# Transformer layer: state-space and attention mixing, then Strassen-type gated feed-forward

A Trainium2 kernel in Tile, and a series of changes to it. Each change is traced through the code, then its result is given.

The kernel normalises the input, computes state-space and attention heads as generators stepped between weight chunks, projects the mixed result, and then runs a gated feed-forward part. Most matrix products use hi and lo parts of each operand, three products per term, summed in PSUM. The feed-forward part is a list `items` of seven products P1 to P7 per group; for each item TensorE runs its matmuls and `step_slot(k)` then runs `events[k]`, `split_lo`, `after[k]` and `split`. Gated pairs are summed in the one-slot tile `gt`, stored to the DRAM tiles `gd`, and loaded back by `b_load` and split by `b_split` for three down passes. Tile derives the semaphores and slot waits from the accesses; the kernel opens `tc.manual_schedule()`, and the traces take each engine's work in the order in which the code issues it.

## The inputs

The reference program's inputs, by name, type and shape:

~~~text
x: float32 [1, 512, 2048]
norm1_w: float32 [1, 2048]
w_in: float32 [1, 2048, 5648]
q_norm_w: float32 [1, 128]
k_norm_w: float32 [1, 128]
ssm_conv_w: float32 [1, 4, 1536]
ssm_conv_b: float32 [1, 1536]
dt_bias: float32 [1, 16]
a_log: float32 [1, 16]
d_skip: float32 [1, 16]
ssm_norm_w: float32 [1, 1024]
w_out: float32 [1, 2048, 2048]
norm2_w: float32 [1, 2048]
w_up: float32 [1, 2048, 11264]
ffn_conv_w: float32 [1, 3, 11264]
ffn_conv_b: float32 [1, 11264]
w_down: float32 [1, 5632, 2048]
~~~

## The kernel

This version passes the check below. Parts that the changes do not touch are left out, as marked.

~~~python
import math
from contextlib import ExitStack
import concourse.bass as bass
import concourse.tile as tile
from concourse import mybir
from concourse._compat import with_exitstack
import concourse._compat as _compat
def _warn_once_fixed(msg, *args, **kwargs):
    kwargs.pop("level", None)
    pass
_compat.warn_once_per_call_stack = _warn_once_fixed
_compat.log.warn_once_per_call_stack = _warn_once_fixed
try:
    import concourse.bass as _b
    _b.log.warn_once_per_call_stack = _warn_once_fixed
except Exception:
    pass
F32 = mybir.dt.float32
F32R = mybir.dt.float32r
BF = mybir.dt.bfloat16
AF = mybir.ActivationFunctionType
OP = mybir.AluOpType
AX = mybir.AxisListType
D = 2048
S = 512
NK = D // 128
DH = 128
NH = 8
FF = 5632
NF = FF // 128
EPS = 1e-6
NEG = -1e30
# ... lines 33 to 37 left out
NPC = _n
_PC["fcw"], _PC["fcb"], NPF = 0, 264, 352
OT = [x for j in range(8) for x in (j, j + 8)]
PASSES = [(0, 7), (7, 8), (15, 7)]
KT1, KT3, K11, KT2, K21, K22, KT4 = range(7)
PLACE = [4, 5, 0, 6, 2, 3, 7]
KIND = {"P5": KT1, "P7": KT3, "P1": K11, "P6": KT2, "P2": K21, "P3": K22, "P4": KT4}
def plan():
    L = []
    def fm(c0):
        L.extend(("fm", c0, h) for h in range(2))
    XB = 4096
# ... lines 50 to 52 left out
    def pair(p):
        h = 2 * p
        L.extend(("kv", p, k) for k in range(0, NK, 2))
        fm(h * DH), fm(h * DH + DH)
# ... lines 57 to 63 left out
OK_ORDER = [8, 9, 10, 11, 0, 1, 2, 3, 4, 5, 12, 13, 14, 15, 6, 7]
def layout(x, norm1_w, w_in, q_norm_w, k_norm_w, ssm_conv_w, ssm_conv_b, dt_bias, a_log,
# ... lines 66 to 69 left out
    W = w_in[0].reshape(NK, 128, -1)
    def pack(blk):
        return blk.transpose(1, 0, 2).reshape(128, -1)
# ... lines 73 to 93 left out
    wu = c(Wu.transpose(4, 3, 0, 2, 1, 5).reshape(-1, 128, 1024))
    Wd = w_down[0].reshape(NF // 2, 2, 128, NK // 2, 2, 128)
    wds = [Wd[f:f + n].transpose(3, 4, 1, 2, 0, 5).reshape(NK // 2, 4, 128, n * 128) for f, n in PASSES]
    pp = np.zeros((128, NPC), x.dtype)
    pf = np.zeros((128, NPF), x.dtype)
    def put(name, arr, pp=pp):
        pp[:, _PC[name]:_PC[name] + arr.shape[1]] = arr
# ... lines 101 to 112 left out
class Paced:
    def __init__(self, eng, key, clk):
        self.eng, self.key, self.clk = eng, key, clk
# ... lines 116 to 132 left out
    def __getattr__(self, name):
        fn = getattr(self.eng, name)
        def call(out, *args, **kw):
            c = self.clk
            t = c[self.key]
            if c["last"][0] != self.key and self.key != "pe":
                t = max(t, c["last"][1])
            c[self.key] = t + self.cost(name, out, args)
            if self.key != "pe":
                for x in (*args, *kw.values()):
                    n = getattr(getattr(x, "tensor", None), "name", None)
                    if n in c["sm"]:
                        c["sm"][n] = c[self.key]
            c["last"] = (self.key, c[self.key])
            return fn(out, *args, **kw)
        return call
@with_exitstack
def body(ctx, tc, xT, wi, wz, wo, wu, wd0, wd1, wd2, pp, pf, outT, dbg={}):
    nc = tc.nc
    clk = {"pe": 0.0, "act": 0.0, "dve": 0.0, "pool": 0.0, "last": ("pe", 0.0), "sm": {}}
    V, A_, T, G = (Paced(e, k, clk) for e, k in
                   ((nc.vector, "dve"), (nc.scalar, "act"), (nc.tensor, "pe"), (nc.gpsimd, "pool")))
    spaces = iter(range(100))
    consts = ctx.enter_context(tc.tile_pool(name="consts", bufs=1))
    pstack = ExitStack()
    psum = pstack.enter_context(tc.tile_pool(name="psum", bufs=4, space=bass.MemoryType.PSUM))
    dram = ctx.enter_context(tc.tile_pool(name="scratch", bufs=1, space=bass.MemoryType.DRAM))
    ab, cw, work, pre = ExitStack(), ExitStack(), ExitStack(), ExitStack()
    wpool = ab.enter_context(tc.tile_pool(name="w", bufs=3))
    def space(pool, n):
        pool.tile([128, n // 4], F32, name="space%d" % next(spaces), bufs=1)
    abp = ab.enter_context(tc.tile_pool(name="ab", bufs=1))
    cpool = cw.enter_context(tc.tile_pool(name="c", bufs=1, side="right"))
    wk = work.enter_context(tc.tile_pool(name="work", bufs=1, side="right"))
    ctx.enter_context(tc.manual_schedule())
    def acc_tile():
        return psum.tile([128, 512], F32, name="acc", bufs=5)
    def sm_tile():
        p = psum.tile([128, 512], F32, name="sm", bufs=3)
        clk["sm"][p[:].tensor.name] = clk["pe"] + 9.0
        while len(clk["sm"]) > 3:
            del clk["sm"][next(iter(clk["sm"]))]
        return p
    RW = 1024
    WT, BEHIND_256 = 640, 112
    BEHIND = 2.5
# ... lines 179 to 181 left out
    def add_chunk(src, width, cuts, uses):
        ci = len(raw_q)
        raw_q.append((src, width))
        o = 0
        for w, u in zip(cuts, uses):
            pieces.append((ci, o, w, u))
            o += w
    raws, his, ready = {}, {}, {}
    def issue_dma(upto):
        while state["dma"] <= min(upto, len(raw_q) - 1):
            ci = state["dma"]
            src, width = raw_q[ci]
            r = wpool.tile([128, RW], F32, name="raw")
# ... lines 195 to 203 left out
    def issue_split(upto):
        while state["split"] <= min(upto, len(pieces) - 1):
# ... lines 206 to 209 left out
            h = wpool.tile([128, WT], F32R, name="hi")[:, c:c + w]
            l = wpool.tile([128, WT], F32R, name="lo")[:, c:c + w]
            src = raws[ci][:, o:o + w]
            clk["last"] = ("pe", clk["pe"])
            for x in ([slice(0, 128), slice(128, w)] if i == 0 else [slice(0, w)]):
                A_.activation(h[:, x], src[:, x], AF.Copy)
# ... lines 216 to 219 left out
    def dump(n, ap):
        if n in dbg:
            nc.sync.dma_start(dbg[n], ap)
    A = [abp.tile([128, S], F32R, name=f"A{k}") for k in range(NK)]
    B = [abp.tile([128, S], F32R, name=f"B{k}") for k in range(NK)]
    early = {4: F32R, 5: F32R, 6: F32R, 7: F32R, 12: F32R, 13: F32R, 14: F32}
    C = [cpool.tile([128, 2 * S if k == 14 else S], early.get(k, F32), name=f"C{k}") for k in range(NK - 1)] + [None]
    first_minus = [C[14]]
    first_v, late_c = C[4:8], C[12:14]
    for k in early:
        C[k] = None
    def mix_tile(k):
        if C[k] is None:
            if k > 13:
                t = cpool.tile([128, 2 * S], F32, name="C14")
                C[14], C[15] = t[:, :S], t[:, S:]
            else:
                C[k] = cpool.tile([128, S], F32, name="C%d" % k)
        return C[k]
    par = consts.tile([128, NPC], F32, name="par")
    identf = consts.tile([128, 128], F32, name="identf")
    identb = consts.tile([128, 128], BF, name="identb")
    tri = consts.tile([128, 128], F32, name="tri")
    ones = consts.tile([128, 128], F32, name="ones")
    maskb = consts.tile([128, 256], BF, name="maskb")
    rbc = consts.tile([128, S], F32, name="rbc")
    rstd = consts.tile([128, 4], F32, name="rstd")
    epsms = consts.tile([128, 4], F32, name="epsms")
    nhalf = consts.tile([128, 8], F32, name="nhalf")
    ebase = consts.tile([128, 1], F32, name="ebase")
    ea_log = consts.tile([128, 16], F32, name="ea_log")
    def pc(name, i=0, n=1):
        o = _PC[name] + i
        return (p2["par"] if name[0] == "f" else par)[:, o:o + n]
# ... lines 254 to 267 left out
    def stat_mm(ssq, p=None):
        p = sm_tile() if p is None else p
        for t in range(4):
            T.matmul(p[:, t:t + 1], ssq[:, t * 128:(t + 1) * 128], ones[:, 0:1], start=True, stop=True)
        V.tensor_scalar(rstd, p[:, 0:4], 1.0 / D, EPS, op0=OP.mult, op1=OP.add)
    def stat_bc(p=None):
        p = sm_tile() if p is None else p
        for t in range(4):
            T.transpose(p[:, t * 128:(t + 1) * 128], rstd[:, t:t + 1].to_broadcast([128, 128]), identf)
        A_.activation(rbc, p, AF.Copy)
    def g_norm1(ssq):
        yield
        stat_mm(ssq)
        V.tensor_scalar(epsms, rstd, EPS, None, op0=OP.mult)
        G.tensor_tensor(rstd, rstd, nhalf[:, 0:4], op=OP.pow)
        G.tensor_tensor(ea_log, ebase.to_broadcast([128, 16]), pc("alog", 0, 16), op=OP.pow)
        yield
        stat_bc()
        st["n1"] = True
    def tmp():
        return wk.tile([128, 516], F32, name="t", bufs=5)
    u_s = [wk.tile([128, 516], F32, name=n) for n in ("u", "u2")]
    st = {}
    gens = []
    def spawn(g, urgent=False):
        step([g, 0.0, urgent, 0, 1])
    def step(e):
        clk["last"] = ("pe", clk["pe"])
        old = clk["pe"], clk["act"], clk["dve"], clk["pool"]
        e[3] = 0
# ... lines 298 to 316 left out
    def advance(force=False):
        for e in list(gens):
            e[3] += 1
            ready_ = clk["pe"] >= max([e[1], *list(clk["sm"].values())[:e[4]]] if len(clk["sm"]) > 2 else [e[1]])
            if force or (e[2] and (ready_ or e[3] > 1 and e[2] is True)) or \
                    (ready_ and max(clk["act"], clk["dve"]) < clk["pe"] + BEHIND):
                step(e)
    locks = set()
    def lock(n, need):
        while n in locks:
            st["need"] = need
            yield
        locks.add(n)
    def ssm_group(g):
        return dict(xs=wk.tile([128, 4, 512], F32, name="xs"),
                    Bf=wk.tile([128, S], F32, name="Bf"), Bt=wk.tile([128, 4, 128], F32, name="Bt"),
                    Cf=wk.tile([128, S], F32, name="Cf"), sz=wk.tile([128, 4, 512], F32, name="sz"))
    def conv_in(acc, ci):
        V.tensor_tensor(u_s[ci % 2][:, 3:515], acc, rbc, op=OP.mult)
# ... lines 336 to 359 left out
    dtr = wk.tile([128, 4, 16], F32, name="dtr")
    loga = wk.tile([128, 4, 16], F32, name="loga")
    def g_dt():
        yield
        f = lambda x: x.rearrange("p a b -> p (a b)")
        d = f(dtr)
        xde = wk.tile([128, 512], F32, name="xde")
# ... lines 367 to 384 left out
    def g_ssm(g, sg):
# ... lines 386 to 388 left out
        acs = wk.tile([128, 4, 8], F32, name="acs")
        ex = wk.tile([128, 3, 4, 8], F32, name="ex")
        la = wk.tile([128, 4, 8], F32, name="la")
# ... lines 392 to 396 left out
        for i, m in enumerate((tri, ones)):
            T.matmul(p[:, i * 32:(i + 1) * 32], m, la.rearrange("p a b -> p (a b)"), start=True, stop=True)
        fl = lambda i: ex[:, i].rearrange("p a b -> p (a b)")
        V.tensor_copy(acs.rearrange("p a b -> p (a b)"), p[:, :32])
        V.tensor_copy(fl(2), p[:, 32:64])
# ... lines 402 to 404 left out
        h = wk.tile([128, 512], F32, name="h")
        st["need"] = 2
        yield
        pr = sm_tile()
        T.transpose(pr[:32, :128], acs.rearrange("p a b -> p (a b)"), identf)
        row = wk.tile([32, 128], F32, name="row")
        V.tensor_copy(row, pr[:32, :128])
        drow = dram.tile([4, 8, 128], F32, name="drow%d" % g)
        nc.sync.dma_start(drow.rearrange("a b c -> (a b) c"), row)
# ... lines 414 to 418 left out
        V.tensor_tensor(cbm, pb.rearrange("p (a b) -> p a b", a=4), tri[:, None, :].to_broadcast([128, 4, 128]),
                        op=OP.mult)
        bc = lambda x: x[:, :, None].to_broadcast([128, 8, 64])
        hv = lambda x: x.rearrange("p (a b) -> p a b", a=8)
        for c in range(4):
            say = "ready" if g and c > 1 else None
            cs = slice(c * 128, (c + 1) * 128)
            E = [wk.tile([128, 4, 128], F32, name="E", bufs=2) for _ in range(2)]
# ... lines 427 to 436 left out
            xdt = wk.tile([128, 512], F32, name="xdt")
            xde = wk.tile([128, 512], F32, name="xde")
# ... lines 439 to 450 left out
            y = wk.tile([128, 512], F32, name="y")
# ... lines 452 to 470 left out
            ss = wk.tile([128, 1], F32, name="ss", bufs=2)
# ... lines 472 to 484 left out
    def g_q(acc, hd):
        qh = wk.tile([128, S], F32R, name="qh", bufs=2)
        ql = wk.tile([128, S], F32R, name="ql", bufs=2)
# ... lines 488 to 493 left out
        scq = wk.tile([128, 4], F32, name="scq", bufs=3)
# ... lines 495 to 500 left out
        hd["scq"] = scq
    def g_keys(pr):
        yield
        ss = pr["ss"]
        for h in range(2):
            sq = tmp()[:, :S]
            A_.activation(sq, pr["k"][:, 2 * h:2 * h + 2, :].rearrange("p a b -> p (a b)"), AF.Square)
            V.reduce_sum(ss[:, 2 * h:2 * h + 2, :], sq.rearrange("p (a i b) -> p a i b", a=2, i=2), axis=AX.X)
        V.scalar_tensor_tensor(ss, ss, 1.0 / DH, epsms[:, :, None].to_broadcast([128, 4, 2]), op0=OP.mult, op1=OP.add)
        yield "soon"
        G.tensor_tensor(ss.rearrange("p a b -> p (a b)"), ss.rearrange("p a b -> p (a b)"), nhalf, op=OP.pow)
        pr["rk"] = True
    def g_head(hd):
        pr, i = hd["pair"], hd["i"] % 2
        say = "ready" if hd["i"] > 5 else None
        while "rk" not in pr:
            yield say
        while hd["i"] > 1 and "head%d" % (hd["i"] - 2) not in st:
            yield say
        k = pr["k"][:, :, i * 128:(i + 1) * 128]
        V.tensor_tensor(k, k, pr["ss"][:, :, i:i + 1].to_broadcast([128, 4, 128]), op=OP.mult)
        yield say
        p = sm_tile()
# ... lines 524 to 531 left out
        for half in range(2):
# ... lines 533 to 537 left out
            Pt = [wk.tile([128, 512], F32, name="P", bufs=2) for _ in range(nb_)]
            def pv(i):
                return Pt[i][:, :w] if half else Pt[0][:, i * 256:(i + 1) * 256]
            ps = [sm_tile() for _ in range(nb_)]
            def sv(i):
                return ps[i][:, :w] if half else ps[0][:, i * 256:(i + 1) * 256]
            mx = wk.tile([128, 2], F32, name="mx", bufs=2)
            sm = wk.tile([128, 2], F32, name="sum", bufs=2)
            nb = wk.tile([128, 2], F32, name="nb", bufs=2)
# ... lines 547 to 568 left out
            ph = wk.tile([128, 4, 256], F32R, name="PTh")
            pl = wk.tile([128, 4, 256], F32R, name="PTl")
# ... lines 571 to 581 left out
            yield say
            vh, vl = pr["v"]
            po = sm_tile()
            hc = slice((hd["i"] % 2) * 128, (hd["i"] % 2) * 128 + 128)
# ... lines 586 to 592 left out
        st["head%d" % hd["i"]] = True
    def mm3(out, ah, al, bh, bl, first, last):
        T.matmul(out, ah, bh, start=first, stop=False)
        T.matmul(out, ah, bl, start=False, stop=False)
        T.matmul(out, al, bh, start=False, stop=last)
    def fm_uses(R, k0, nks, nk_tot, box, done):
        uses = []
        for nk in nks:
            def use(h, l, k0=k0, nk=nk):
                if k0 == 0:
                    box["acc"] = acc_tile()
                for kk in range(nk):
                    k = k0 + kk
                    rh, rl = R(k)
                    mm3(box["acc"], h[:, kk * 128:(kk + 1) * 128], l[:, kk * 128:(kk + 1) * 128], rh, rl,
                        k == 0, k == nk_tot - 1)
                if k0 + nk == nk_tot:
                    done(box["acc"])
# ... lines 611 to 614 left out
        def use(h, l):
            if pre is not None:
                pre(k)
            if k == 0:
                box["acc"] = [acc_tile() for _ in range(4)]
            rh, rl = R(k)
            for t in range(4):
                ts_ = slice(t * 128, (t + 1) * 128)
                mm3(box["acc"][t], h[:, ts_], l[:, ts_], rh, rl, k == 0, k == NK - 1)
                if k == NK - 1:
                    done(t, box["acc"][t])
# ... lines 626 to 645 left out
    XR = lambda k: (A[k], B[k])
    ssq_box = {}
    def load_x(k):
        t = tmp()[:, :S]
        nc.sync.dma_start(t, xT[k])
        ssq_box[k] = t
    def prep_x(k):
        t = ssq_box[k]
        A_.activation(A[k], t, AF.Copy, scale=pc("nw1", k))
        V.scalar_tensor_tensor(B[k], t, pc("nw1", k), A[k].bitcast(F32), op0=OP.mult, op1=OP.subtract)
    def sq_x(k):
        t = ssq_box.pop(k)
        if k == 0:
            ssq_box["s"] = wk.tile([128, S], F32, name="y")
            A_.activation(ssq_box["s"], t, AF.Square)
        else:
            A_.activation(t, t, AF.Square)
            V.tensor_tensor(ssq_box["s"], ssq_box["s"], t, op=OP.add)
    sgs = {}
    ii = [0, 0]
    def next_src(kind):
        j = 1 if kind == "z0" else 0
        src = (wz if j else wi)[ii[j]]
        ii[j] += 1
        return src
    def add_fm(done):
        box = {}
        for h in range(2):
            add_chunk(next_src("fm"), 1024, [512, 512], fm_uses(XR, 8 * h, [4, 4], NK, box, done))
    def conv_done(g, kind, ci, fi=0):
        def done(acc):
            if g not in sgs:
                sgs[g] = ssm_group(g)
            spawn(g_conv(acc, ci, sgs[g], kind, fi), True)
        return done
    def wide(done, srcs, R, pre=None, tok=False):
        box = {}
        for k in range(0, NK, 2):
            mk = (lambda kk: tok_use(kk, 1, 512, box, done)) if tok else \
                 (lambda kk: wide_use(R, kk, box, done, pre))
            add_chunk(srcs(k), 1024, [512, 512], [mk(k), mk(k + 1)])
    def first_pre(k):
        if k + 4 < NK:
            load_x(k + 4)
        if k + 3 < NK:
            prep_x(k + 3)
            sq_x(k + 3)
        if k == NK - 2:
            spawn(g_norm1(ssq_box["s"]), True)
    first_acc = {}
    def g_first():
        while "n1" not in st:
            yield
        for t in range(4):
            if t == 2:
                conv_in(first_acc[2], 2), conv_in(first_acc[3], 3)
            spawn(g_conv(first_acc[t] if t < 2 else None, t, sgs[0], "xs", t), True)
            yield
            if t < 2:
                yield
    def done_first(t, acc):
        first_acc[t] = acc
        if t == 3:
            sgs[0] = ssm_group(0)
            spawn(g_first(), True)
    wide(done_first, lambda k: next_src("wide"), XR, pre=first_pre)
    add_fm(conv_done(0, "Bf", 8))
    add_fm(conv_done(0, "Cf", 10))
# ... lines 714 to 732 left out
    def key_home(i):
        if i == 1:
            return late_c
        if i == 3 or i == 5:
            return [cpool.tile([128, S], F32R, name="C%d" % k) for k in ((12, 13) if i == 3 else (7, 6))]
        if i == 7:
            return [wk.tile([128, 4, 256], F32R, name=n)[:, :2, :].rearrange("p a b -> p (a b)") for n in ("vh", "vl")]
        return [wk.tile([128, S], F32R, name=n) for n in ("kh", "kl")]
    def v_home(p):
        if p == 0:
            x = [first_v[t // 2][:, t % 2 * 256:t % 2 * 256 + 256] for t in range(8)]
            return x[:4], x[4:]
        if p == 3:
            x = [wk.tile([128, 1024], F32R, name="s1t", bufs=2) for _ in range(2)]
            return [[y[:, t * 256:(t + 1) * 256] for t in range(4)] for y in x]
        x = [wk.tile([128, 4, 256], F32R, name=n) for n in ("vh", "vl")]
        return [[y[:, t, :] for t in range(4)] for y in x]
    def add_pair(p):
        pr = {}
        hds = [{"i": 2 * p + i, "pair": pr} for i in range(2)]
        def kv_done(t, acc):
            if t == 0:
                pr["v"] = v_home(p)
                pr["k"] = wk.tile([128, 4, 256], F32, name="kt")
                pr["ss"] = wk.tile([128, 4, 2], F32, name="rk", bufs=2)
            vh, vl = (x[t] for x in pr["v"])
            A_.activation(vh, acc[:, 256:], AF.Copy, scale=rstd[:, t:t + 1])
            V.tensor_copy(pr["k"][:, t, :], acc[:, :256])
            V.scalar_tensor_tensor(vl, acc[:, 256:], rstd[:, t:t + 1], vh.bitcast(F32),
                                   op0=OP.mult, op1=OP.subtract)
            if t == 3:
                spawn(g_keys(pr))
                for hd in hds:
                    spawn(g_head(hd))
        wide(kv_done, lambda k: next_src("wide"), XR, tok=True)
        for hd in hds:
            add_fm(lambda acc, hd=hd: spawn(g_q(acc, hd)))
    add_pair(0)
    add_pair(1)
# ... lines 772 to 775 left out
    def z1_done(t, acc):
        A_.activation(sgs[1]["sz"][:, t, :], acc, AF.Silu, scale=rstd[:, t:t + 1])
        if t == 3:
            st["sz1"] = True
            spawn(g_ssm(1, sgs[1]))
    wide(z1_done, lambda k: next_src("wide"), XR, tok=True)
    add_pair(2)
    add_pair(3)
    def split_mix(i):
        k = OK_ORDER[i]
        name = "ssm%d" % ((k - 8) // 4) if k >= 8 else "head%d" % k
        while name not in st:
            advance(True)
        dump("mix%d" % k, C[k])
        A_.activation(A[i], C[k], AF.Copy)
        V.tensor_tensor(B[i], C[k], A[i].bitcast(F32), op=OP.subtract)
    p2 = {}
    def phase2():
        while gens:
            advance(True)
        work.close()
        cw.close()
        p2["cmb"] = ctx.enter_context(tc.tile_pool(name="cmb", bufs=1, side="right"))
        p2["kinds"] = [None] * 7
        for t in (KT1, KT3, K11, KT2, K21):
            p2["kinds"][t] = cmb_tile(t)
        p2["pool"] = work.enter_context(tc.tile_pool(name="work2", bufs=1, side="right"))
        p2["pre"] = pre.enter_context(tc.tile_pool(name="pre", bufs=1, side="right"))
        p2["ssq"] = rbc
    def cmb_tile(t):
        pool = p2["cmb"] if t < K22 else p2["cmbl"]
        return pool.tile([128, 2, 8, 256], F32R, name="cmb%d" % t)
    x2d = [dram.tile([128, 2, S], F32, name="x2d%d" % j) for j in range(NK // 2)]
    xd = dram.tile([128, 8, 2, 256], F32, name="xd")
    xin = {}
    def load_xin(i):
        xin[i] = p2["pool"].tile([128, S], F32, name="xin", bufs=4)
        nc.sync.dma_start(xin[i], xT[OT[i]])
    def sums(E, g, part=None):
        if part != 1:
            E.tensor_tensor(g[:, 4:6, :], g[:, 1:4:2, :], g[:, 0:2, :], op=OP.subtract)
        if part != 0:
            E.tensor_tensor(g[:, 6, :], g[:, 3, :], g[:, 4, :], op=OP.subtract)
            E.tensor_tensor(g[:, 7, :], g[:, 2, :], g[:, 6, :], op=OP.subtract)
    def square(t, i):
        if i == 0:
            A_.activation(p2["ssq"], t, AF.Square)
        else:
            q = p2["pool"].tile([128, S], F32, name="sq")
            A_.activation(q, t, AF.Square)
            V.tensor_tensor(p2["ssq"], p2["ssq"], q, op=OP.add)
    def g_x2(acc, i):
# ... lines 828 to 836 left out
        if i % 2 == 0:
            p2["g%d" % (i // 2)] = p2["pool"].tile([128, 8, 256], F32, name="gx", bufs=2)
# ... lines 839 to 844 left out
        def kind(k):
            o = p2["kinds"][k][:, :, i // 2, :]
            A_.activation(o[:, 0], g[:, PLACE[k], :], AF.Copy)
            V.tensor_tensor(o[:, 1], g[:, PLACE[k], :], o[:, 0].bitcast(F32), op=OP.subtract)
# ... lines 849 to 866 left out
        if i == NK - 1:
            q = box["ps"].tile([128, 512], F32, name="y")
# ... lines 869 to 876 left out
    MR = lambda k: (A[k], B[k])
    out_start = len(pieces)
    wide(lambda t, acc: spawn(g_x2(acc, t)), lambda k: wo[k // 2], MR)
    for i in range(4, NK):
        box = {}
        for h in range(2):
            add_chunk(wo[8 + (i - 4) * 2 + h], 1024, [512, 512],
                      fm_uses(MR, 8 * h, [4, 4], NK, box, lambda acc, i=i: spawn(g_x2(acc, i)) if i < NK - 1 else last_acc.append(acc)))
    pre_op = {}
    def early_split(x, src):
        h, l = (p2["pre"].tile([128, 1024], F32R, name=n + x) for n in ("hi", "lo"))
        A_.activation(h, src, AF.Copy)
        V.tensor_tensor(l, src, h.bitcast(F32), op=OP.subtract)
        pre_op[x] = (h, l)
    def early_sum():
        pre_op["s"] = p2["pre"].tile([128, 1024], F32, name="sum0")
        space(p2["pre"], 448)
        V.tensor_tensor(pre_op["s"], raws[n_raw + 1], raws[n_raw + 2], op=OP.add)
# ... lines 895 to 902 left out
    warm = psum.tile([128, 512], F32, name="acc", bufs=5)
# ... lines 904 to 916 left out
    blocks = []
    for i in range(NF):
        blocks.append([wu[4 * i + b] for b in range(4)])
    for p in range(len(PASSES)):
        for m in range(NK // 2):
            blocks.append([(wd0, wd1, wd2)[p][m][b] for b in range(4)])
    MINUS = [1, 2] + list(range(NF - 2, NF + 4))
    SUMMED = [NF - 4, NF - 3] + [x for x in range(NF + 4, NF + 20) if (x - NF) % 8 < 4 or (x - NF) % 8 > 5]
# ... lines 925 to 927 left out
    def presum(i):
        for q, g in enumerate(SUMMED):
            w = blocks[g][2].shape[-1]
            o = i - 7 * q + q // 2
            if o == 12:
                s1t[g] = wk.tile([128, 1024], F32, name="s1t", bufs=2)
                nc.sync.dma_start(s1t[g][:, :w], blocks[g][2])
            elif o == 15 and g in MINUS:
                s3t[g] = first_minus.pop() if first_minus else cpool.tile([128, 2 * S], F32, name="C14")
# ... lines 937 to 941 left out
            elif o == 21:
                s1d[g] = dram.tile([128, w], F32, name="s1d%d" % g)
                nc.sync.dma_start(s1d[g], s1t.pop(g)[:, :w])
            elif o == 23 and g in s3t:
                s3d[g] = dram.tile([128, w], F32, name="s3d%d" % g)
# ... lines 947 to 968 left out
    ab.close()
    ve, se, pe, po, sy = nc.vector, nc.scalar, nc.tensor, nc.gpsimd, nc.sync
    lp = ctx.enter_context(tc.tile_pool(name="w2", bufs=1, reuse_waits="tile"))
    p2["cmbl"] = lp
    def side_tile(pool, shape, name, bufs=1):
        return pool.tile([128] + shape, F32, name=name, bufs=bufs)
    groups = []
    up_kinds = p2["kinds"]
    for i in range(NF):
        groups.append(dict(ph="up", i=i, n=8, kinds=up_kinds))
    for p, (f, n) in enumerate(PASSES):
        kinds = [None] * 7
        for m in range(NK // 2):
# ... lines 982 to 989 left out
    def put(gi, *names):
        for x in names:
            if 0 <= gi < len(groups):
                pos[gi, x] = len(items)
                items.append((gi, x))
    ENTRY = "P5x P3o P1x P4o P6x P5y P2x P1y P7x P6y P2y P3x P7y P4x P3y"
    CYCLE = "P5x P4o P1x P5y P6x P1y P2x P6y P7x P2y P3x P7y P4x P3y"
    EXIT = "P5x P4o P1x P5y P6x P1y P7x P6y P3x P2x P4x P7y P2y"
    LAST = "P5x P3o P1x P4o P6x P5y P2x P1y P7x P6y P3x P7y P4x P3y P2y P4y"
    ORDER = {NF - 2: ENTRY, NF: CYCLE, NF + 2: EXIT, NF + 6: ENTRY, NF + 8: CYCLE, NF + 10: EXIT,
             NF + 14: ENTRY, NF + 16: CYCLE, NF + 18: EXIT, NF + 22: LAST}
    near = {x for c in ORDER for x in (c, c + 1)}
    quick = {0} | {x for x in near if x >= NF and (x - NF) % 8 < 4}
    put(0, "P1", "P5", "P2", "P6", "P7")
    gi = 1
# ... lines 1005 to 1009 left out
    raw, chain, parts = {}, {0: pre_op["s"]}, {0: pre_op["P1"]}
    cols = lambda gi: groups[gi]["n"] * 128
    def load(gi, name):
        if name == "21":
            r = lp.tile([128, 1024], F32, name="rawb", bufs=2)
        else:
            r = lp.tile([128, 1024], F32, name="rawa", bufs=4)
        sy.dma_start(r[:, :cols(gi)], groups[gi]["src"][name[:2]])
        raw[gi, name] = r
    def load_s1(gi):
        load(gi, "s1")
        chain[gi] = raw.pop((gi, "s1"))
    def add(gi, name):
# ... lines 1023 to 1027 left out
        if name == "s1":
            chain[gi] = box["ps"].tile([128, 1024], F32, name="s", bufs=2)
# ... lines 1030 to 1036 left out
        if name == "s2":
            if gi in s1d:
                chain[gi] = box["ps"].tile([128, 1024], F32, name="s", bufs=2)
# ... lines 1040 to 1042 left out
    SOURCE = {"P1": "11", "P2": "12", "P4": "22b", "P7": "21"}
    def split(k):
        if k >= len(items):
            return
        gi, x = items[k]
        n = cols(gi)
        src = raw[gi, SOURCE[x]] if x in SOURCE else chain[gi]
        h = lp.tile([128, 1024], F32R, name="hi2", bufs=3)
        se.activation(h[:, :n], src[:, :n], AF.Copy)
        parts[k] = (h, src)
    def split_lo(k):
        if k >= len(items):
            return
        n = cols(items[k][0])
        h, src = parts[k]
        l = lp.tile([128, 1024], F32R, name="lo2", bufs=2)
        ve.tensor_tensor(l[:, :n], src[:, :n], h[:, :n].bitcast(F32), op=OP.subtract)
        parts[k] = (h, l)
    events, after = {}, {}
    def at(slot, fn, *args, where=events):
        where.setdefault(slot, []).append(lambda: fn(*args))
    for gi in range(len(groups)):
        p5, p1 = pos[gi, "P5"], pos[gi, "P1"]
# ... lines 1066 to 1084 left out
        elif gi:
            at(p5 - (4 if gi in near else 3) if gi > 1 else 1, add, gi, "s1", where=after)
        if gi and gi not in s3d:
            at(s3, add, gi, "s3", where=after)
        elif not gi:
            at(0, add, gi, "s3", where=after)
        if gi not in s1d:
            at(s2, add, gi, "s2")
        at(pos[gi, "P3"] - (4 if gi in near else 3), add, gi, "s4")
    gd = [dram.tile([128, n, 8, 256], F32, name="gd%d" % p) for p, (f, n) in enumerate(PASSES)]
    lds = []
    b_list = []
    def b_load(k):
        if k >= len(b_list):
            return
        p, t, h = b_list[k]
        m = PASSES[p][1] - 4 if h else 4
        if k < 2:
            ld = side_tile(lp, [4, 256], "acc_s", 2)
        else:
            ld = side_tile(box["pool"], [4, 256], "ld", box["depth"])
        sy.dma_start(ld[:, :m, :], gd[p][:, 4 * h:4 * h + m, PLACE[t], :])
        lds.append(ld)
    def b_split(k):
        p, t, h = b_list[k]
        ph = [g for g in groups if g["ph"] == "down" and g["p"] == p][0]["kinds"]
        m = PASSES[p][1] - 4 if h else 4
        if h == 0:
            ph[t] = cmb_tile(t)
        ld = lds.pop(0)
        hi, lo = (ph[t][:, x, 4 * h:4 * h + m, :] for x in range(2))
        se.activation(hi, ld[:, :m, :], AF.Copy)
        ve.tensor_tensor(lo, ld[:, :m, :], hi.bitcast(F32), op=OP.subtract)
        if t == K22 and h:
            twin(ph, PASSES[p][1])
    def down_pool():
        up_stack.close()
        box["pool"] = ctx.enter_context(tc.tile_pool(name="down", bufs=1, side="right", reuse_waits="tile"))
        box["depth"] = 5
    for p in range(len(PASSES)):
        g0 = NF + 8 * p
        base = pos[g0 - 2, "P5"]
        slots = [7, 8, 10, 11, 12, 14, 15, 16, 18, 19, 20, 22, 23, 25]
        k0 = len(b_list)
        b_list += [(p, t, h) for t in (KT1, K11, KT2, K21, KT3, K22, KT4) for h in range(2)]
        early = 5
        loads = [1 + q // 2 if q < early else slots[q - 5] + 3 for q in range(14)]
        if p == 0:
            slots = [7, 8, 11, 12, 14, 15, 16, 17, 18, 19, 22, 23, 24, 25]
            loads[early:] = [slots[q - 3] + 1 for q in range(early, 14)]
        for q in range(14):
            at(base + slots[q], b_split, k0 + q, where=after)
        for q in range(14):
            at(base + loads[q], b_load, k0 + q)
        if p == 0:
            at(base + 47, down_pool, where=after)
    def twin(kinds, n):
        box["twin"] = lp.tile([128, 8, 256], F32R, name="twin")
        A_.activation(box["twin"][:, :n, :], kinds[K22][:, 0, :n, :].bitcast(F32), AF.Copy)
    x_ld = []
    def x_load(n):
        if n < 4:
            x_ld.append(side_tile(box["pool"], [4, 256], "ld", 3) if n else side_tile(lp, [4, 256], "acc_s", 2))
            sy.dma_start(x_ld[n], xd[:, 4 * (n % 2):4 * (n % 2) + 4, n // 2, :])
    def x_split(n):
        t, h = (K22, KT4)[n // 2], n % 2
        if n == 0:
            space(lp, 448)
        if h == 0:
            up_kinds[t] = cmb_tile(t)
        o = up_kinds[t][:, :, 4 * h:4 * h + 4, :]
        se.activation(o[:, 0], x_ld[n], AF.Copy)
        ve.tensor_tensor(o[:, 1], x_ld[n], o[:, 0].bitcast(F32), op=OP.subtract)
        x_load(n + 3)
        if n == 3:
# ... lines 1160 to 1164 left out
    DEPOSIT = lambda g: g["p"] < 2 or g["m"] < 3
    def down_after(g, x):
# ... lines 1167 to 1178 left out
        if g is groups[-1]:
            done = {"P7": (1, hi), "P3": (0, hi), "P2": (0, lo), "P4": (1, lo)}.get(x)
            if done:
                sy.dma_start(outT[2 * g["m"] + done[0]][:, done[1]], a[:, done[0], done[1]])
        elif x == "P4":
            m, end = g["m"], pos[groups.index(g), "P4"]
            out = outT[2 * m:2 * m + 2].rearrange("t p s -> p t s")
            if DEPOSIT(g):
                po.dma_start(x2d[m], a, accum_op=OP.add)
                if g["p"] == 2:
                    at(end + 6, sy.dma_start, out, x2d[m])
            else:
                at(end + 1, sy.dma_start, out, a)
    def up_after(g, x):
        X, i = g["X"], g["i"]
# ... lines 1194 to 1203 left out
        else:
            ve.tensor_tensor(uv[:, 2:258], X[:, :256], rbc[:, :256], op=OP.mult)
            up_side(i, ug, uv)
    def up_side(i, ug, uv):
        pool = box["pool"]
        tt = {}
        def conv(u, ci, name, n):
            if n == 0:
                tt[name] = side_tile(pool, [S], name)
                se.activation(tt[name], u[:, 2:514], AF.Identity, bias=pc("fcb", ci), scale=pc("fcw", ci * 3 + 2))
            ve.scalar_tensor_tensor(tt[name], u[:, n:n + S], pc("fcw", ci * 3 + n), tt[name],
                                    op0=OP.mult, op1=OP.add)
        def val0():
            conv(uv, NF + i, "tv", 0)
            se.activation(tt["tg"], tt["tg"], AF.Silu)
        def last():
            if i % 2 == 0:
                box["gt"] = side_tile(pool, [8, 256], "gt")
            o = 2 * (i % 2)
            ve.tensor_tensor(box["gt"][:, o:o + 2, :].rearrange("p a b -> p (a b)"), tt["tg"], tt["tv"], op=OP.mult)
        def t_sums(n):
            sums(ve, box["gt"], n)
            if n:
                pr = i // 2
                p = max(q for q in range(3) if PASSES[q][0] <= pr)
                at(t0 + (11 if i < NF - 3 else 17 if i < NF - 1 else 10), sy.dma_start, gd[p][:, pr - PASSES[p][0]], box["gt"])
        t0 = pos[i, "P4"] + {NF - 2: 15, NF - 1: 19}.get(i, 0)
        for d, fn in ((0, lambda: ve.tensor_tensor(ug[:, 2:514], ug[:, 2:514], rbc, op=OP.mult)),
                      (1, lambda: ve.tensor_tensor(uv[:, 258:514], uv[:, 258:514], rbc[:, 256:], op=OP.mult)),
                      (3, lambda: conv(ug, i, "tg", 0)), (4, lambda: conv(ug, i, "tg", 1)), (5, val0),
                      (6, lambda: conv(uv, NF + i, "tv", 1)), (6, last)):
            at(t0 + d, fn, where=after)
        if i % 2:
            at(t0 + (14 if i == NF - 3 else 7), t_sums, 0, where=after)
            at(t0 + (10 if i < NF - 3 else 15 if i < NF - 1 else 8), t_sums, 1, where=after)
    def down_acc(gi):
        g = groups[gi]
        m, p = g["m"], g["p"]
        if gi < NF + 5 and gi != NF + 2:
            a = g["acc"] = side_tile(lp, [2, S], "acc_s", 2)
        elif gi == NF + 2:
            a = g["acc"] = side_tile(box["pool"], [2, S], "ld", 3)
        else:
            a = g["acc"] = side_tile(box["pool"], [2, S], "acc", 4)
        if not DEPOSIT(g):
            sy.dma_start(a, x2d[m])
    for gi, g in enumerate(groups):
        if g["ph"] == "down":
            p5 = pos[gi, "P5"]
            at(p5 - (1 if DEPOSIT(g) else 6), down_acc, gi, where=after)
    up_stack = ExitStack()
    def start_up():
        pre.close()
        work.close()
        box["pool"] = up_stack.enter_context(tc.tile_pool(name="up", bufs=1, side="right", reuse_waits="tile"))
        box["depth"] = 3
        for n in ("ug0", "uv0", "ug1", "uv1"):
            box[n] = box["pool"].tile([128, 516], F32, name=n)
            ve.memset(box[n][:, 0:2], 0.0)
        x_load(1), x_load(2)
    at(3, lambda: stat_mm(p2["ssq"], box["ps"].tile([128, 512], F32, name="y")))
    at(5, lambda: G.tensor_tensor(rstd, rstd, nhalf[:, 0:4], op=OP.pow))
    at(6, lambda: stat_bc(box["ps"].tile([128, 512], F32, name="y")))
    def run(slot, where=events):
        for fn in where.pop(slot, ()):
            fn()
    def step_slot(slot):
        run(slot)
        if slot > 1:
            split_lo(slot + 2)
        run(slot, after)
        if slot > 0 and slot != 2:
            split(slot + 3)
    for n in range(2):
        po.memset(lp.tile([128, 1024], F32, name="rawa", bufs=4)[:, :1], 0.0)
    for name in ("12", "11", "21"):
        load(0, name)
    p2["s2"] = lp.tile([128, 1024], F32, name="acc_s", bufs=2)
    p2["par"] = lp.tile([128, NPF], F32, name="par2")
    sy.dma_start(p2["par"], pf)
    x_load(0)
    last = g_x2(last_acc[0], NK - 1)
    split(1), split_lo(1)
    split(2)
    next(last)
    split_lo(2)
    for _ in range(3):
        next(last)
    pstack.close()
    box["ps"] = ctx.enter_context(tc.tile_pool(name="psum2", bufs=2, space=bass.MemoryType.PSUM,
                                               reuse_waits="tile"))
    for slot in range(min(events), 0):
        run(slot)
    split(3)
    next(last)
    split_lo(3)
    next(last)
    at(2, lambda: list(last), where=after)
    events[3].insert(0, lambda: split(5))
    for k, (gi, x) in enumerate(items):
        g = groups[gi]
        if x == "P5" and gi or k == 0:
            g["X"] = box["ps"].tile([128, 512], F32, name="x")
        if x == "P2":
            g["Y"] = box["ps"].tile([128, 512], F32, name="y")
        out = g["Y"][:, :256] if x == "P2" else g["X"][:, 256:] if x in ("P5", "P3") else g["X"][:, :256]
        h, l = parts.pop(k)
        bk = g["kinds"][KIND[x]]
        n = g["n"]
        fresh = x in ("P5", "P2") if k > 1 else k == 0
        if x == "P3" and (gi in (1, 2, 4, 15, 30) or gi >= NF and g["m"] in (1, 2, 4)):
            tw = box["twin"]
            for a, b, last in ((h, bk[:, 1], False), (h, bk[:, 0], False), (l, tw, True)):
                for q in range(n):
                    pe.matmul(out, a[:, q * 128:(q + 1) * 128], b[:, q, :], start=False,
                              stop=last and q == n - 1, skip_group_check=True)
            (up_after if g["ph"] == "up" else down_after)(g, x)
            step_slot(k)
            continue
        if gi >= NF and g["m"] == 0:
            for a, b, last in ((h, bk[:, 0], False), (l, bk[:, 0], False), (h, bk[:, 1], True)):
                for q in range(n):
                    pe.matmul(out, a[:, q * 128:(q + 1) * 128], b[:, q, :], start=fresh and q == 0 and a is h and not last,
                              stop=last and q == n - 1, skip_group_check=True)
            down_after(g, x)
            step_slot(k)
# ... lines 1330 to 1348 left out
_DRAM = ["xT", "wi", "wz", "wo", "wu", "wd0", "wd1", "wd2", "pp", "pf"]
def kernel(**inputs):
# ... lines 1351 to 1356 left out
    args = [nc.dram_tensor(n, arrays[n].shape, mybir.dt.from_np(arrays[n].dtype), kind="ExternalInput").ap()
            for n in _DRAM]
    args.append(nc.dram_tensor("outT", (NK, 128, S), F32, kind="ExternalOutput").ap())
# ... lines 1360 to 1365 left out
~~~

## The check

Each version is built for the chip and then run in the instruction-level simulator with its race detector on. The run must end, and the outputs must be finite and agree with the reference within bounds. A version can fail by a data race (a PSUM bank conflict among them), a semaphore race, a deadlock, NaN or inf, wrong values, a read of memory that it has not written, or a refusal by the build. The simulator fills memory that was never written with NaN and refuses most reads of bytes that still belong to an earlier tile. Tile gives a tile its slot at its first write; tiles of one tag take their slots in the order in which the code first writes them, while other ready work may be reordered; a deadlock over slots is found when the kernel is built.

## Change 1, to the kernel above

~~~diff
--- before.py
+++ after.py
@@ -1226,7 +1226,7 @@
             if n:
                 pr = i // 2
                 p = max(q for q in range(3) if PASSES[q][0] <= pr)
-                at(t0 + (11 if i < NF - 3 else 17 if i < NF - 1 else 10), sy.dma_start, gd[p][:, pr - PASSES[p][0]], box["gt"])
+                at(t0 + (11 if i < NF - 3 else 26 if i < NF - 1 else 10), sy.dma_start, gd[p][:, pr - PASSES[p][0]], box["gt"])
         t0 = pos[i, "P4"] + {NF - 2: 15, NF - 1: 19}.get(i, 0)
         for d, fn in ((0, lambda: ve.tensor_tensor(ug[:, 2:514], ug[:, 2:514], rbc, op=OP.mult)),
                       (1, lambda: ve.tensor_tensor(uv[:, 258:514], uv[:, 258:514], rbc[:, 256:], op=OP.mult)),
@@ -1235,7 +1235,7 @@
             at(t0 + d, fn, where=after)
         if i % 2:
             at(t0 + (14 if i == NF - 3 else 7), t_sums, 0, where=after)
-            at(t0 + (10 if i < NF - 3 else 15 if i < NF - 1 else 8), t_sums, 1, where=after)
+            at(t0 + (10 if i < NF - 3 else 24 if i < NF - 1 else 8), t_sums, 1, where=after)
     def down_acc(gi):
         g = groups[gi]
         m, p = g["m"], g["p"]
@@ -1298,7 +1298,7 @@
     next(last)
     split_lo(3)
     next(last)
-    at(2, lambda: list(last), where=after)
+    at(2, lambda: list(last))
     events[3].insert(0, lambda: split(5))
     for k, (gi, x) in enumerate(items):
         g = groups[gi]
~~~

The change runs the second `t_sums` part of group `NF - 3` at `t0 + 24` and its store to `gd` at `t0 + 26`, and issues `list(last)` in slot 2's `events` list instead of `after`. Two things are to be checked: whether `box["gt"]` still names that pair's tile when both later steps run, and whether the rest of `last` has its operands written and its pools open there.

In `ENTRY`, placed for groups `NF - 2` (x) and `NF - 1` (y), `P4o` is entry 3 and `P4x` entry 13, counted from 0. With `t0` that of group `NF - 3`, `pos[NF - 2, "P4"]` is therefore `t0 + 10`, and the `last` of group `NF - 2` runs at 10 + 15 + 6, which is `t0 + 31`. Until then `box["gt"]` is not rebound and the single `gt` slot is not wanted again. The sums run in `after` of `t0 + 24` and file the store two slots ahead, at `t0 + 26`. Both use the old tile, and its last reader is issued five slots before the slot is needed.

In `step_slot(2)` the `events` list runs before `split_lo(4)` and `after`. The six `next(last)` calls and the opening of `psum2` all precede the loop. The entry moves ahead of `split_lo(4)`, which handles `parts[4]` and `lo2`, and of any `after` entries of that slot, such as `add`, which work on weight tiles. A pool still open at the old point is open at an earlier one. Item 2's matmuls still come before it; item 3's matmuls and the `stat_mm` of slot 3 still follow it.

Verdict: it passes the check.

Result: the version passed the check.

## Change 2, on top of change 1

~~~diff
--- before.py
+++ after.py
@@ -1128,10 +1128,11 @@
         k0 = len(b_list)
         b_list += [(p, t, h) for t in (KT1, K11, KT2, K21, KT3, K22, KT4) for h in range(2)]
         early = 5
-        loads = [1 + q // 2 if q < early else slots[q - 5] + 3 for q in range(14)]
+        loads = [2 * q - 8 + (q == 0) if q < early else slots[q - 5] + 3 for q in range(14)]
         if p == 0:
-            slots = [7, 8, 11, 12, 14, 15, 16, 17, 18, 19, 22, 23, 24, 25]
-            loads[early:] = [slots[q - 3] + 1 for q in range(early, 14)]
+            loads[:early] = [1, 1, 2, 2, 3]
+            slots = [7, 8, 11, 12, 14, 15, 16, 17, 19, 20, 22, 23, 24, 25]
+            loads[early:] = [12, 13, 15, 16, 17, 18, 20, 21, 23]
         for q in range(14):
             at(base + slots[q], b_split, k0 + q, where=after)
         for q in range(14):
~~~

The change issues the first five `b_load` calls of the second and third passes around and before `base`, and in the first pass shifts two `b_split` slots and two loads by one slot. Two things are to be checked: whether every early load finds the `down` pool open and a free `ld` slot, and whether each first-pass load follows the `b_split` that last reads its `ld` slot.

From the `ENTRY` of groups `NF - 2` to that of `NF + 6` lie eight groups of seven items: 15 + 14 + 13 in the three strings and 14 for `NF + 4` and `NF + 5`. The second pass's `base` is thus the first's plus 56, and its first load, at `base - 7`, falls in first-pass slot 49. `down_pool` runs in slot 47, so the pool is `down` with 5 `ld` slots. Loads at -7, -6, -4, -2 and 0 take all five; the sixth, at 10, follows the `b_split` at 7, and each later one stands three slots behind the split that frees its slot. The third pass starts 56 slots later again, after the second's last `b_split` at 25.

In the first pass tiles 0 and 1 use `acc_s`, and `ld` has 3 slots, so load q needs the slot of tile q - 3. Loads 5 to 13 stand at 12, 13, 15, 16, 17, 18, 20, 21, 23; splits 2 to 10 at 11, 12, 14, 15, 16, 17, 19, 20, 22. Each load is one slot behind its split. The moved splits of `KT3`, at 19 and 20, precede group `NF`'s P7 at 23.

Verdict: it passes the check.

Result: the version passed the check.

## Change 3, on top of change 2

~~~diff
--- before.py
+++ after.py
@@ -1227,7 +1227,7 @@
             if n:
                 pr = i // 2
                 p = max(q for q in range(3) if PASSES[q][0] <= pr)
-                at(t0 + (11 if i < NF - 3 else 26 if i < NF - 1 else 10), sy.dma_start, gd[p][:, pr - PASSES[p][0]], box["gt"])
+                at(t0 + (11 if i < NF - 3 else 17 if i < NF - 1 else 10), sy.dma_start, gd[p][:, pr - PASSES[p][0]], box["gt"])
         t0 = pos[i, "P4"] + {NF - 2: 15, NF - 1: 19}.get(i, 0)
         for d, fn in ((0, lambda: ve.tensor_tensor(ug[:, 2:514], ug[:, 2:514], rbc, op=OP.mult)),
                       (1, lambda: ve.tensor_tensor(uv[:, 258:514], uv[:, 258:514], rbc[:, 256:], op=OP.mult)),
@@ -1236,7 +1236,7 @@
             at(t0 + d, fn, where=after)
         if i % 2:
             at(t0 + (14 if i == NF - 3 else 7), t_sums, 0, where=after)
-            at(t0 + (10 if i < NF - 3 else 24 if i < NF - 1 else 8), t_sums, 1, where=after)
+            at(t0 + (10 if i < NF - 3 else 15 if i < NF - 1 else 8), t_sums, 1, where=after)
     def down_acc(gi):
         g = groups[gi]
         m, p = g["m"], g["p"]
@@ -1299,7 +1299,7 @@
     next(last)
     split_lo(3)
     next(last)
-    at(2, lambda: list(last))
+    at(2, lambda: list(last), where=after)
     events[3].insert(0, lambda: split(5))
     for k, (gi, x) in enumerate(items):
         g = groups[gi]
~~~

The change puts group `NF - 3`'s second `t_sums` part back at `t0 + 15` and its store at `t0 + 17`, and `list(last)` back into slot 2's `after` list, keeping the newer load slots. Two things are to be checked: whether the rest of `last` writes `p2["ssq"]` before its reader, and whether the store to `gd` reads `box["gt"]` with all its sums written.

`step_slot(2)` runs `events`, then `split_lo(4)`, then `after`. Item 2's matmuls are issued before it and item 3's after it, so the move of `list(last)` changes its place against no item's matmuls, and hence against no matmul that reads the kinds tiles. `p2["ssq"]` is read by `stat_mm` in slot 3, one slot later. `split_lo(4)`, now ahead on VectorE, needs the `hi2` part made by `split(4)` in slot 1 and a `lo2` slot freed by item 2's matmuls, both issued earlier; it needs nothing from `last`.

For pair 20, `last` fills rows 0 to 3 of `gt`. Part 0 of `sums`, at `t0 + 14`, writes rows 4 and 5; part 1, at `t0 + 15`, writes rows 6 and 7 and files the store for `t0 + 17`, a slot still to run. The store therefore follows the writes of all eight rows. The next `gt` is first written at `t0 + 31` (10 slots between the two P4 entries in `ENTRY`, plus 15 and 6). The third pass's first load, at `base - 7`, is `t0 + 102`, long after row 5 of `gd[2]` is stored.

Verdict: it passes the check.

Result: the version passed the check.

## Change 4, on top of change 2

~~~diff
--- before.py
+++ after.py
@@ -1227,7 +1227,7 @@
             if n:
                 pr = i // 2
                 p = max(q for q in range(3) if PASSES[q][0] <= pr)
-                at(t0 + (11 if i < NF - 3 else 26 if i < NF - 1 else 10), sy.dma_start, gd[p][:, pr - PASSES[p][0]], box["gt"])
+                at(t0 + (11 if i < NF - 3 else 17 if i < NF - 1 else 10), sy.dma_start, gd[p][:, pr - PASSES[p][0]], box["gt"])
         t0 = pos[i, "P4"] + {NF - 2: 15, NF - 1: 19}.get(i, 0)
         for d, fn in ((0, lambda: ve.tensor_tensor(ug[:, 2:514], ug[:, 2:514], rbc, op=OP.mult)),
                       (1, lambda: ve.tensor_tensor(uv[:, 258:514], uv[:, 258:514], rbc[:, 256:], op=OP.mult)),
~~~

The change files the store of group `NF - 3`'s `box["gt"]` to `gd` at `t0 + 17` and leaves the second `t_sums` part at `t0 + 24`. Two things are to be checked: whether every row of `gd[2]` is written before the third pass's `b_load` reads it, and whether the slot in which `t_sums` files the store is still to be run at that moment.

`PASSES[2]` is (15, 7), so `gd[2]` has rows 0 to 6 for pairs 15 to 21, and group `NF - 3` (41) closes pair 20, row 5. The other pairs file their store for one or two slots after the `t_sums` call that files it. For row 5 the call runs in `after` of `t0 + 24` and files `events[t0 + 17]`.

That slot was run seven slots earlier. `run` pops only the current number, so no later slot issues the store, and it can come only behind every load that the slots put on `sy`. `gt` has one slot in `up`, and a tile is released after all its accessors. At `t0 + 31` the `last` of group `NF - 2` needs that slot on VectorE, whose work `tc.manual_schedule()` keeps in the order of the code. `split_lo` stops behind it, the three `hi2` slots stay held, the four `rawa` slots are not freed, and the next `load` blocks `sy` ahead of the store that would free `gt`.

Second, `b_load` would read row 5 unwritten from `t0 + 103`. The slot circle is met first, at build time.

Verdict: it deadlocks.

Result: the version deadlocked.

~~~text
DeadlockException: Deadlock detected!
Tile gt_17914 (needed by I-17915, InstTensorTensor from kernel.py::1224) is waiting for a slot of tag 'gt' (without tag= or offset=, a tile's tag is its name) of pool 'up' (bufs=1); all of that tag's slots are held by gt_16876.
Tile rawa_17996 (needed by I-17997, InstDMACopy from kernel.py::1017) is waiting for a slot of tag 'rawa' (without tag= or offset=, a tile's tag is its name) of pool 'w2' (bufs=4); all of that tag's slots are held by rawa_17841, rawa_17872, rawa_17909, rawa_17940.
Tile hi2_18000 (needed by I-18001, InstActivation from kernel.py::1051) is waiting for a slot of tag 'hi2' (without tag= or offset=, a tile's tag is its name) of pool 'w2' (bufs=3); all of that tag's slots are held by hi2_17916, hi2_17945, hi2_17972.
[cut]
~~~

## Change 5, to the kernel above

~~~diff
--- before.py
+++ after.py
@@ -1226,7 +1226,7 @@
             if n:
                 pr = i // 2
                 p = max(q for q in range(3) if PASSES[q][0] <= pr)
-                at(t0 + (11 if i < NF - 3 else 17 if i < NF - 1 else 10), sy.dma_start, gd[p][:, pr - PASSES[p][0]], box["gt"])
+                at(t0 + (11 if i < NF - 3 else 26 if i < NF - 1 else 10), sy.dma_start, gd[p][:, pr - PASSES[p][0]], box["gt"])
         t0 = pos[i, "P4"] + {NF - 2: 15, NF - 1: 19}.get(i, 0)
         for d, fn in ((0, lambda: ve.tensor_tensor(ug[:, 2:514], ug[:, 2:514], rbc, op=OP.mult)),
                       (1, lambda: ve.tensor_tensor(uv[:, 258:514], uv[:, 258:514], rbc[:, 256:], op=OP.mult)),
~~~

The change files the store of group `NF - 3`'s `box["gt"]` to `gd` at `t0 + 26` and leaves the second `t_sums` part at `t0 + 15`. Two things are to be checked: whether the store is issued before the next pair's `last` first writes its own `gt` tile, and whether `gd[2]` holds that pair's sums before the third pass's `b_load` reads them.

Part 1 of `t_sums` runs in `after` of `t0 + 15` and calls `at(t0 + 26, ...)`, eleven slots ahead, so the entry is still to run. `box["gt"]` is an argument of that call and is evaluated there, so the store is bound to this pair's tile. In `ENTRY`, counted from 0, `P4o` is entry 3 and `P4x` entry 13, so the `last` of group `NF - 2`, which makes the next `gt`, runs at 10 + 15 + 6, that is `t0 + 31`. The store is issued five slots before it, and the DVE write waits for the one slot until the store has read it. `down_pool` closes `up` at `base + 47` of the first pass, which is `t0 + 44`, also later.

Group 41 is pair 20, row 5 of `gd[2]` by `PASSES[2] = (15, 7)`. The third pass's `base` is two times 56 items after the first's, so its first load, at `base + 1`, is `t0 + 110`. The store at `t0 + 26` precedes it by 84 slots, and since `gd[2]` is a Tile-managed DRAM tile, a load that reads row 5 waits for the store's completion.

Verdict: it passes the check.

Result: the version passed the check.

## Change 6, to the kernel above

~~~diff
--- before.py
+++ after.py
@@ -1235,7 +1235,7 @@
             at(t0 + d, fn, where=after)
         if i % 2:
             at(t0 + (14 if i == NF - 3 else 7), t_sums, 0, where=after)
-            at(t0 + (10 if i < NF - 3 else 15 if i < NF - 1 else 8), t_sums, 1, where=after)
+            at(t0 + (10 if i < NF - 3 else 24 if i < NF - 1 else 8), t_sums, 1, where=after)
     def down_acc(gi):
         g = groups[gi]
         m, p = g["m"], g["p"]
~~~

The change runs the second `t_sums` part of group `NF - 3` at `t0 + 24` and leaves the slot in which it files the store to `gd` at `t0 + 17`. Two things are to be checked: whether the filed slot is still to be run when `t_sums` calls `at`, and whether `box["gt"]` still names that pair's tile when the second part runs.

Part 1 of `t_sums` runs in `after` of `t0 + 24`, and its call files the store under `events[t0 + 17]`. `run` takes `where.pop(slot, ())` for the current slot only, and slot `t0 + 17` was popped seven slots before. No later slot issues the store, so it can come only behind every load that the slots put on `sy`.

`box["gt"]` is rebound in the `last` of group `NF - 2`, at 10 + 15 + 6, which is `t0 + 31`; part 1 thus still works on its own tile. But `gt` has one slot, and the old tile is released only after all its accessors, the store included. The DVE write at `t0 + 31` waits. `tc.manual_schedule()` keeps VectorE's work in the order of the code, so `split_lo` stops; three `hi2` tiles and four `rawa` tiles stay held; the next `rawa` load blocks `sy`. The store that would free `gt` stands behind that load, and the circle is closed.

Row 5 of `gd[2]` would also be unwritten when the third pass loads it, but those slots come later and the deadlock is found at build.

Verdict: it deadlocks.

Result: the version deadlocked.

~~~text
DeadlockException: Deadlock detected!
Tile gt_17914 (needed by I-17915, InstTensorTensor from kernel.py::1223) is waiting for a slot of tag 'gt' (without tag= or offset=, a tile's tag is its name) of pool 'up' (bufs=1); all of that tag's slots are held by gt_16876.
Tile rawa_17996 (needed by I-17997, InstDMACopy from kernel.py::1017) is waiting for a slot of tag 'rawa' (without tag= or offset=, a tile's tag is its name) of pool 'w2' (bufs=4); all of that tag's slots are held by rawa_17841, rawa_17872, rawa_17909, rawa_17940.
Tile hi2_18000 (needed by I-18001, InstActivation from kernel.py::1051) is waiting for a slot of tag 'hi2' (without tag= or offset=, a tile's tag is its name) of pool 'w2' (bufs=3); all of that tag's slots are held by hi2_17916, hi2_17945, hi2_17972.
[cut]
~~~
